# A change to a kernel

A Trainium2 kernel in raw Bass. Each change is traced through the code before it is run; then its result is given, and at the end why.

## The inputs

From the reference program:

~~~python
D_MODEL = 1024
BATCH = 1
SEQ = 1024
DEPTH = 2
N_EVEN = (DEPTH + 1) // 2
N_ODD = DEPTH // 2
DN_ALPHA = (2.0 * DEPTH) ** 0.25
DN_BETA = (8.0 * DEPTH) ** -0.25
RNN_WIDTH = D_MODEL // 2
RNN_HEADS = 8
RNN_HEAD_DIM = RNN_WIDTH // RNN_HEADS
CONV_WIDTH = 4
RG_C = 8.0
MLA_HEADS = 8
MLA_NOPE = 64
MLA_ROPE = 32
MLA_V = 64
MLA_Q_RANK = D_MODEL // 4
MLA_KV_RANK = D_MODEL // 8
MLA_WIDTH = MLA_HEADS * MLA_V
ROPE_THETA = 10000.0
Q_BLOCK = 128
AB_WIDTH = RNN_WIDTH + MLA_WIDTH
AB_IN = RNN_WIDTH + AB_WIDTH + MLA_Q_RANK + MLA_KV_RANK + MLA_ROPE
SSD_INNER = 2 * D_MODEL
SSD_HEAD_DIM = 64
SSD_HEADS = SSD_INNER // SSD_HEAD_DIM
SSD_GROUPS = 4
SSD_STATE = 128
SSD_CHUNK = 128
SSD_CONV_DIM = SSD_INNER + 2 * SSD_GROUPS * SSD_STATE
SSD_IN = SSD_INNER + SSD_CONV_DIM + SSD_HEADS
DEPTH_2 = 1
MIX_WIDTH = D_MODEL
ATTN_WIDTH = MIX_WIDTH // 2
SSM_WIDTH = MIX_WIDTH - ATTN_WIDTH
HEAD_DIM = 64
N_HEADS = ATTN_WIDTH // HEAD_DIM
BLOCK = 128
SSM_GROUP = 16
D_FF = 2816
def setup_inputs(seed=0):
    out = dict(first_inputs(seed))
    for name, value in second_inputs(seed + 1).items():
        if name != "x":
            out[name + "_2"] = value
    return out
def setup_inputs(seed=0):
    import zlib
    import numpy as np
    out = dict(_drawn_inputs(seed))
    spreads = {}
    factors = {'ab_conv_b': 2.693,
     'ab_gate_a_b': 8.0,
     'ab_gate_x_b': 8.0,
     'mla_q_norm': 8.0,
     'mla_kv_norm': 8.0,
     'ssd_conv_b': 4.148,
     'a_re_2': 200.0,
     'b_glu_2': 23.167,
     'ffn2_post_g_2': 3.542,
     'a_im_2': 33.296,
     'log_dt_2': 37.944,
     'b_re_2': 45.32,
     'b_im_2': 46.936,
     'c_re_2': 45.472,
     'c_im_2': 46.256}
    for name, (base, spread) in spreads.items():
        noise = np.random.default_rng([zlib.crc32(name.encode()), seed]).standard_normal(out[name].shape)
        drawn = base * np.exp(spread * noise) if base else spread * noise
        out[name] = __import__('jax').numpy.asarray(drawn.astype(out[name].dtype))
    for name, factor in factors.items():
        out[name] = (out[name] * factor).astype(out[name].dtype)
    return out
~~~

## The kernel

This version passes the check below. Parts that the changes do not touch are left out, as marked.

~~~python
import math
from contextlib import ExitStack
import numpy as np
import concourse.bass as bass
from concourse import mybir
F32 = mybir.dt.float32
F32R = mybir.dt.float32r
I32 = mybir.dt.int32
ALU = mybir.AluOpType
ACT = mybir.ActivationFunctionType
P = 128
SEQ = 1024
D = 1024
KT = D // P
TT = SEQ // P
HALF = 512
RNN = 512
MLA_HEADS, NOPE, ROPE = 8, 64, 32
Q_RANK, KV_RANK = 256, 128
AB_IN = RNN + 1024 + Q_RANK + KV_RANK + ROPE
MLA_SCALE = (NOPE + ROPE) ** -0.5
DN_ALPHA = 4.0 ** 0.25
SSD_INNER, SSD_HEADS, SSD_GROUPS, SSD_P = 2048, 32, 4, 64
HPG = SSD_HEADS // SSD_GROUPS
GW = SSD_INNER // SSD_GROUPS
# ... lines 26 to 29 left out
ATT_HEADS, HD = 8, 64
NEG = -1.0e30
# ... lines 32 to 63 left out
    at = 0
# ... lines 65 to 72 left out
class Steps:
    def __init__(self, eng, sem):
        self.eng, self.sem, self.n, self.i, self.per = eng, sem, 0, None, 0
# ... lines 76 to 79 left out
    def wait(self, mark=None):
        k = self.n if mark is None else mark
        self.eng.wait_ge(self.sem, k if self.i is None else k + self.i * self.per)
    def link(self, ins):
        self(ins)
        self.wait()
    def enter(self, i, per):
        self.i, self.per, self.start = i, per, self.n
    def leave(self, turns):
        assert self.n - self.start == self.per, (self.n - self.start, self.per)
        self.n, self.i = self.start + turns * self.per, None
# ... lines 91 to 94 left out
def _build(nc, ctx, ins, out):
    sems = {}
    def sem(name):
        if name not in sems:
            sems[name] = ctx.enter_context(nc.semaphore(name))
        return sems[name]
    base = 16512
    def at(name, kib, shape, dt=F32):
        return nc.alloc_sbuf_tensor_at(name, shape, dt, offset=base + int(kib * 1024))
# ... lines 104 to 106 left out
    IDENT = at("IDENT", 24, [P, P])
    ONES = at("ONES", 24.5, [P, P])
    GT = at("GT", 25, [P, P])
    LE = at("LE", 25.5, [P, P])
# ... lines 111 to 117 stand in the diff
    ACC = at("ACC", 32, [P, KT, SEQ])
    XH = at("XH", 64, [P, KT, SEQ], F32R)
    XL = at("XL", 96, [P, KT, SEQ], F32R)
    HH = at("HH", 128, [P, KT, SEQ], F32R)
    HL = at("HL", 160, [P, KT, SEQ], F32R)
    T = [at(f"T{k}", 192 + 4 * k, [P, SEQ]) for k in range(3)]
# ... lines 124 to 127 left out
    G = at("G", 128, [P, KT, SEQ])
    Y = at("Y", 160, [P, KT, SEQ])
    RG = [at(f"RG{k}", 64 + 16 * k, [P, 4, SEQ]) for k in range(4)]
    BD = at("BD", 112, [P, 2, 4, P])
    NB = [at(f"NB{k}", 116 + 4 * k, [P, SEQ]) for k in range(3)]
    POSI = at("POSI", 200, [P, SEQ], I32)
    QT = at("QT", 64, [P, 2, SEQ])
# ... lines 135 to 147 stand in the diff
    SYT = at("SYT", 128, [P, TT, GW])
    BT = at("BT", 144, [P, SEQ])
    CT = at("CT", 148, [P, SEQ])
    BTOK = at("BTOK", 152, [P, TT, P])
# ... lines 152 to 154 left out
    XTOK = at("XTOK", 176, [P, TT, GW])
# ... lines 156 to 161 left out
    MQ = at("MQ", 128, [P, 4, SEQ])
    MK = at("MK", 144, [P, 4, SEQ])
    MV = at("MV", 160, [P, TT, 512])
# ... lines 165 to 171 stand in the diff
    GIN = at("GIN", 96, [P, S5_Q, 2, P])
    RMT = at("RMT", 192, [P, S5_Q, S5_N])
# ... lines 174 to 198 left out
    SQP = at("SQP", 156, [P, 2, HALF])
    RP = at("RP", 188, [P, 2, HALF])
    SQQ = [at("SQQ0", 204, [P, HALF]), at("SQQ1", 29.75, [P, HALF])]
    RPRE = T[2]
    PS = [ctx.enter_context(nc.psum_tensor(f"PS{k}", [P, 1024], F32)) for k in range(2)]
    PA = ctx.enter_context(nc.psum_tensor("PA", [P, 1024], F32))
    PB = ctx.enter_context(nc.psum_tensor("PB", [P, 1024], F32))
    XRES = nc.dram_tensor("x_residual", [KT, P, SEQ], F32, kind="Internal").ap()
    CS_D = nc.dram_tensor("ssd_decay_sums", [TT * SSD_HEADS, P], F32, kind="Internal").ap()
# ... lines 208 to 218 left out
    def load_block(sp, b, src, cols=1024, i=None, per=0, kt=KT, view=None):
# ... lines 220 to 222 left out
        for dst, part in (view(WS[:, s]) if view else [(WS[:, s, 0:cols].rearrange("p (k c) -> p k c", k=kt), src)]):
# ... lines 224 to 246 left out
    def half(h):
        return slice(0, SEQ) if h is None else slice(h * HALF, (h + 1) * HALF)
# ... lines 249 to 267 left out
    NORM = {}
# ... lines 269 to 272 left out
    def norm_squares(act, name, x, wait=None, i=None, bufs=T):
        turn, sq0, kts = NORM[name]
# ... lines 275 to 281 left out
    def norm_rstd(act, steps, name, n, eps, i=None, bufs=T):
        turn, sq0, kts = NORM[name]
# ... lines 284 to 286 left out
    def norm_rows(pe, name, i=None, bufs=T):
        turn, sq0, kts = NORM[name]
# ... lines 289 to 298 left out
    def const_pool(pool, st):
# ... lines 300 to 308 left out
        sel = nc.gpsimd.affine_select
        st(sel(out=IDENT[:], in_=IDENT[:], compare_op=ALU.not_equal, fill=1.0, base=0, pattern=[[-1, P]], channel_multiplier=1))
        st(sel(out=CMASK[:], in_=CMASK[:], compare_op=ALU.is_ge, fill=NEG, base=0, pattern=[[-1, P]], channel_multiplier=1))
        st(sel(out=GT[:], in_=ONES[:], compare_op=ALU.is_gt, fill=0.0, base=0, pattern=[[-1, P]], channel_multiplier=1))
        st(sel(out=LE[:], in_=ONES[:], compare_op=ALU.is_ge, fill=0.0, base=0, pattern=[[1, P]], channel_multiplier=-1))
# ... lines 314 to 321 left out
    def vec_loads():
        rows = lambda a: a.rearrange("(k p) -> p k", p=P)
        yield vec("conv_w", 0, 16).rearrange("p (t k) -> p t k", k=4), ins["ab_conv_w"][0].rearrange("k (t p) -> p t k", p=P)
        for name, src in (("conv_b", "ab_conv_b"), ("ga_b", "ab_gate_a_b"), ("gx_b", "ab_gate_x_b"), ("lam", "ab_lambda"),
                          ("qn", "mla_q_norm"), ("kvn", "mla_kv_norm"), ("ln1_g", "ab_ln_g"), ("ln1_b", "ab_ln_b"),
                          ("ln2_g", "ssd_ln_g"), ("ln2_b", "ssd_ln_b"), ("f1_pre", "ffn1_pre_g_2"),
                          ("f1_post", "ffn1_post_g_2"), ("m_pre", "mix_pre_g_2"), ("m_post", "mix_post_g_2"),
                          ("f2_pre", "ffn2_pre_g_2"), ("f2_post", "ffn2_post_g_2"), ("dsk", "d_skip_2"), ("bglu", "b_glu_2")):
# ... lines 330 to 336 left out
        for name, src in (("dtb", "ssd_dt_bias"), ("alog", "ssd_a_log"), ("ssd_d", "ssd_d")):
# ... lines 338 to 343 left out
        for dst, src in vec_loads():
# ... lines 345 to 350 left out
    PAB = (PA, PB)
# ... lines 352 to 411 left out
    def kr_view(ws):
        w = ws.rearrange("p (k c) -> p k c", k=KT)
        c0 = AB_IN - ROPE
        for r in range(4):
            for half in range(2):
                src = c0 + 16 * (half if r % 2 == 0 else 1 - half)
# ... lines 418 to 423 left out
        load_block(sp, KR_BLOCK, None, view=kr_view)
# ... lines 425 to 459 left out
    def conv(st, dst, b, taps, bias, last_sem):
        v, src = nc.vector, PS[b % 2]
        st.link(v.tensor_scalar(dst, src[:], taps(3), bias, ALU.mult, ALU.add))
        for d in range(1, 4):
            i_ = v.scalar_tensor_tensor(dst[:, d:], src[:, :SEQ - d], taps(3 - d), dst[:, d:], ALU.mult, ALU.add)
# ... lines 465 to 516 left out
    def rg_tensor(pe):
# ... lines 518 to 520 left out
        for t in range(4):
            if t:
                pe.wait_ge(RGS, 2 * t)
            for k in range(2):
                for h in range(2):
                    last = nc.tensor.matmul(PAB[k][:, h * HALF:(h + 1) * HALF], BD[:, k, t], Y[:, t, h * HALF:(h + 1) * HALF],
                                            start=True, stop=True)
                last.then_inc(RGP, 1)
    def rg_scalar(act, st):
        for t in range(4):
            for k, (dst, b) in enumerate(((RGR, "ga_b"), (RGI, "gx_b"))):
                act.wait_ge(RGP, 2 * t + k + 1)
                nc.scalar.activation(dst[:, t], PAB[k][:], ACT.Sigmoid, bias=vec(b, t)).then_inc(RGS, 1)
        act.wait_ge(RGS, 8)
        for t in range(4):
            c = SM[:, 264 + t:265 + t]
            nc.scalar.activation(RGAA[:, t], RGR[:, t], ACT.Exp, scale=c).then_inc(RGA, 1)
            act.wait_ge(RGA, 2 * t + 1)
            nc.scalar.activation(RGR[:, t], RGR[:, t], ACT.Tanh, scale=c).then_inc(RGA, 1)
        q_norm_scalar(act, st)
        for t in range(4):
            act.wait_ge(RGW, t + 1)
            nc.scalar.activation(RGR[:, t], RGR[:, t], ACT.Sqrt, scale=-1.0).then_inc(RGM, 1)
        kv_norm_scalar(act, st)
    def rg_vector(dve, st):
        v = nc.vector
        for t in range(4):
# ... lines 548 to 550 left out
            st.link(v.tensor_tensor(RGI[:, t], RGI[:, t], Y[:, t], ALU.mult))
        q_norm_vector(dve, st)
        for t in range(4):
            dve.wait_ge(RGM, t + 1)
            st.link(v.tensor_tensor(RGI[:, t], RGI[:, t], RGR[:, t], ALU.mult))
# ... lines 556 to 662 stand in the diff
    def q_norm_scalar(act, st):
        norm_squares(act, "q", lambda k: Y[:, 4 + k], bufs=LB)
        norm_rstd(act, st, "q", Q_RANK, EPS6, bufs=LB)
    def kv_norm_scalar(act, st):
        act.wait_ge(QN, 2)
        norm_squares(act, "kv", lambda k: Y[:, 6], bufs=LB)
        norm_rstd(act, st, "kv", KV_RANK, EPS6, bufs=LB)
    def q_norm_vector(dve, st):
# ... lines 671 to 674 left out
        for k in range(2):
            nc.vector.scalar_tensor_tensor(Y[:, 4 + k], Y[:, 4 + k], vec("qn", k), NB[2][:], ALU.mult, ALU.mult).then_inc(QN, 1)
# ... lines 677 to 688 stand in the diff
                head_weights(sp, i, s)
    def head_weights(sp, i, s):
        c = (NOPE + ROPE) * 2 * i + (NOPE + ROPE) * s
        sp.dma_start(WUQ[:, s, :, 0:96], w_uq[:, :, bass.ds(c, 96)]).then_inc(WQL[s], 16)
        sp.dma_start(WUQ[:, s, :, 96:112], w_uq[:, :, bass.ds(c + 80, 16)]).then_inc(WQL[s], 16)
        sp.dma_start(WUQ[:, s, :, 112:128], w_uq[:, :, bass.ds(c + 64, 16)]).then_inc(WQL[s], 16)
        sp.dma_start(WK[:, s], w_ukv[:, bass.ds(2 * P * i + P * s, NOPE)]).then_inc(WQL[s], 16)
    def mla_tensor(pe):
        pe.wait_ge(WKVL, 16)
        pe.wait_ge(RGU, 4)
        pe.wait_ge(QN, 3)
        for t in range(TT):
            if t >= 2:
                pe.wait_ge(VCOP, t - 1)
            nc.tensor.matmul(PAB[t % 2][:, 0:HALF].rearrange("p (h c) -> p h c", h=MLA_HEADS), Y[:, 6, t * P:(t + 1) * P],
# ... lines 704 to 710 stand in the diff
                    c = slice(h * HALF, (h + 1) * HALF)
                    for kt in range(2):
                        nc.tensor.matmul(q[:, c], WUQ[:, s, kt], Y[:, 4 + kt, c], start=(kt == 0), stop=(kt == 1))
# ... lines 714 to 732 stand in the diff
            st(v.tensor_copy(KTT[RR, s], Y[RR, 7]))
# ... lines 734 to 742 stand in the diff
                dve.wait_ge(QKC, 2 * i + s + 1)
# ... lines 744 to 762 stand in the diff
    def gate1_lo(dve, k):
        dve.wait_ge(XHI, TT + k + 1)
        nc.vector.tensor_tensor(HL[:, k], T[k % 2][:], HH[:, k].bitcast(F32), ALU.subtract).then_inc(X_OK, 1)
    def gate1_scalar(act):
        for k in range(KT):
            act.wait_ge(GHI, k + 1)
            nc.scalar.activation(HH[:, k], T[k % 2][:], ACT.Copy).then_inc(XHI, 1)
# ... lines 770 to 776 left out
    def acc_vector(dve, st, b0, n=KT):
        for m in range(n):
            b = b0 + m
            dve.wait_ge(BLOCK_DONE[b % 2], times(b))
            nc.vector.tensor_tensor(ACC[:, m], ACC[:, m], PS[b % 2][:], ALU.add).then_inc(PS_READ[b % 2], 1)
# ... lines 782 to 787 left out
    def ln_vector(dve, st, turn, name, g, b_last, split):
# ... lines 789 to 792 left out
        for k in range(2, KT):
            i_ = v.tensor_tensor(T[2][:], T[2][:], ACC[:, k], ALU.add)
# ... lines 795 to 904 left out
    SMASK = sem("ssd_masked")
# ... lines 906 to 915 left out
    def ssd_load(sp, g, kind, j):
        b = SSD_AT[g, kind, j]
        if kind == "out":
            src = w_ssd_out[g * GW:(g + 1) * GW, j * P:(j + 1) * P].rearrange("(k p) c -> p k c", p=P)
# ... lines 920 to 928 left out
    def ssd_load_sums(sp, g, c):
# ... lines 930 to 938 left out
        src = CS_D[r:r + HPG, :].rearrange("h l -> (h l)").unsqueeze(0).broadcast_to([P, HPG * P])
# ... lines 940 to 999 left out
        src = conv_dst(f)
# ... lines 1001 to 1090 left out
        dst = XTOK[:, :, f * P:(f + 1) * P] if f < 4 else BTOK[:]
# ... lines 1092 to 1167 left out
        nc.gpsimd.affine_select(out=d, in_=d, compare_op=ALU.is_ge, fill=NEG, base=0, pattern=[[0, HPG], [1, P]],
                                channel_multiplier=-1).then_inc(SMASK, 1)
# ... lines 1170 to 1213 left out
        dst = RP[:, h] if m == 0 else SQP[:, m % 2]
# ... lines 1215 to 1247 left out
        dst = RPRE[:, c] if k == 0 else SQQ[k % 2][:]
# ... lines 1249 to 1267 left out
        nc.scalar.activation(r, r, ACT.Exp, scale=-0.5).then_inc(Q_RSTD, 1)
# ... lines 1269 to 1376 left out
        for dst, src in parts:
            pool.dma_start(dst, src.rearrange("k p t -> p k t")).then_inc(RESID, 16)
    GATE_SILU, HID_RAW, HIDH, HIDL = (sem(n) for n in ("gate_silu", "hidden_raw", "hidden_hi", "hidden_lo"))
    HID_TURN = FT + FFN_HEAD
    def ffn_sync(sp, b0, w_in, w_out):
        wi = w_in.rearrange("(k p) c -> p k c", p=P)
        b, f0 = b0, 0
# ... lines 1384 to 1388 left out
        for n, nf in enumerate(FFN_PARTS):
# ... lines 1390 to 1394 left out
            if n < 2:
                with sp.Fori(0, KT // 2) as i:
                    for j in range(2):
                        src = w_out[f0 * P:(f0 + nf) * P, bass.ds((i * 2 + j) * P, P)].rearrange("(k p) c -> p k c", p=P)
                        load_block(sp, b + j, src, cols=nf * P, kt=nf, i=i, per=2)
                b += KT
            else:
                for m in range(2 * KT):
                    src = w_out[f0 * P:(f0 + nf) * P, (m % KT) * P:(m % KT + 1) * P].rearrange("(k p) c -> p k c", p=P)
# ... lines 1404 to 1406 left out
    def ffn_tensor(pe, turn, b0):
        u = 2 * turn
        b, f0 = b0, 0
# ... lines 1410 to 1438 left out
    def ffn_scalar(act, st, turn, b0):
        u, b, f0 = 2 * turn, b0, 0
        n0 = HID_TURN * turn
# ... lines 1442 to 1477 left out
    def ffn_vector(dve, turn, b0):
        v = nc.vector
        u, b, f0 = 2 * turn, b0, 0
        n0 = HID_TURN * turn
# ... lines 1482 to 1508 left out
    MVT, MVC = sem("mix_v_turned"), sem("mix_v_copied")
# ... lines 1510 to 1562 left out
    def mix_dst(j):
        return MQ[:, j] if j < 4 else (MK[:, j - 4] if j < 8 else T[j % 2])
    def mix_vector(dve, st):
        tt = nc.vector.tensor_tensor
        for h in range(2):
            dve.wait_ge(Q_RSTD, 2 + h + 1)
            for j in range(MIX_HEAD):
                b, c = mix_block(j, h), half(h)
                dve.wait_ge(BLOCK_DONE[b % 2], times(b))
                tt(mix_dst(j)[:, c], PS[b % 2][:, c], RPRE[:, c], ALU.mult).then_inc(PS_READ[b % 2], 1)
# ... lines 1573 to 1575 left out
        for j in range(16):
            b = mix_block(j)
            if j >= MIX_HEAD:
# ... lines 1579 to 1581 left out
                if j < 12:
                    i_ = tt(mix_dst(j)[:], PS[b % 2][:], RPRE[:], ALU.mult)
                else:
                    i_ = tt(MU[:, j - 12].rearrange("p (j n) -> p n j", j=S5_T), by_place(PS[b % 2][:]), by_place(RPRE[:]), ALU.mult)
                i_.then_inc(PS_READ[b % 2], 1)
                split_lo(dve, b + 2, cols=cols_of(b + 2))
            if 2 <= j < 9:
                s5_powers(dve, st, j - 2)
            if j == 12:
                multiplicity(dve, st)
        dve.wait_ge(SMALL_A, MULT_LN)
        st.link(nc.vector.scalar_tensor_tensor(LOGC[:], PB[:], -NEG, LOGC[:], ALU.mult, ALU.add))
# ... lines 1594 to 1602 stand in the diff
    def multiplicity(dve, st):
        v = nc.vector
        dve.wait_ge(IOTA, 1)
        dve.wait_ge(MVC, 4)
        st.link(v.tensor_scalar(LOGI[:], DISTI[:], 3, None, ALU.bitwise_and))
        st.link(v.tensor_scalar(PA[:], LOGI[:], 0.0, None, ALU.is_equal))
        st.link(v.scalar_tensor_tensor(PA[:], DISTI[:], 512.0, PA[:], ALU.is_le, ALU.mult))
        st.link(v.tensor_scalar(LOGI[:], DISTI[:], 15, None, ALU.bitwise_and))
        st.link(v.tensor_copy(DIST[:], DISTI[:]))
        st.link(v.scalar_tensor_tensor(PB[:], LOGI[:], 0.0, PA[:], ALU.is_equal, ALU.add))
        st.link(v.scalar_tensor_tensor(PA[:], DIST[:], 128.0, PB[:], ALU.is_le, ALU.add))
# ... lines 1614 to 1654 stand in the diff
        "kernel", "kernel_copied", "toeplitz_zero", "toeplitz", "u_stored", "u_loaded", "inputs", "inputs_read", "states", "y",
        "y_copied", "y_stored", "y_skip", "gelu", "z_hi", "z_lo", "glu", "mixed_hi", "mixed_lo"))
    S5YL = [sem(f"s5_y_loaded{h}") for h in range(2)]
    U_D = nc.dram_tensor("s5_u", [512, SEQ], F32, kind="Internal").ap()
    Y_D = nc.dram_tensor("s5_y", [512, SEQ], F32, kind="Internal").ap()
    def slot(k):
        return SM[:, 32 + 16 * k:48 + 16 * k]
# ... lines 1662 to 1664 left out
    def s5_bank(k):
        return (PA, PB, PS[0], PS[1])[k][:].rearrange("p (q m) -> p q m", q=8)
    def s5_parameter_loads(eng):
        eng.wait_ge(SPILLED, 64)
        eng.wait_ge(XLO_OK, 4 * KT)
        ld = lambda d, s: eng.dma_start(d, s, allow_slow_non_contiguous=True).then_inc(S5L, 16)
# ... lines 1671 to 1678 left out
    def s5_inputs_pool(pool, st):
        tt = nc.gpsimd.tensor_tensor
        pool.wait_ge(SMALL_V, S5PW)
        shape = [P, S5_Q, S5_T, S5_CH]
        a = [RPW[:, k].rearrange("p j q -> p q j").unsqueeze(3).broadcast_to(shape) for k in range(2)]
        b = [BB[:, k].unsqueeze(2).broadcast_to(shape) for k in range(2)]
# ... lines 1685 to 1687 left out
            st.link(tt(GTMP[:], y[0], y[1], ALU.mult))
            st.link(tt(out, out, GTMP[:], op))
# ... lines 1690 to 1696 stand in the diff
            eng.dma_start(UG[16 * j:16 * j + 16], u[j]).then_inc(UGL, 16)
        eng.wait_ge(S5GT, 4)
        nc.gpsimd.memset(TOE[:], 0.0).then_inc(S5Z, 1)
        eng.wait_ge(S5Z, 1)
        eng.wait_ge(S5KC, 4)
        for j in range(S5_T):
            eng.dma_start(TOE[16 * j:16 * j + 16, :, 16 * j:], K0S[0:16, :, 0:P - 16 * j]).then_inc(S5TOE, 16)
        y = Y_D.rearrange("(g c) (j n) -> j c g n", c=S5_CH, j=S5_T)
        for h in range(2):
            g = slice(16 * h, 16 * h + 16)
            eng.wait_ge(S5YC, 2 * h + 2)
            for j in range(S5_T):
                eng.dma_start(y[j][:, g], UG[16 * j:16 * j + 16, g]).then_inc(YD, 16)
            eng.wait_ge(YD, 16 * S5_T * (h + 1))
            eng.dma_start(S5Y[:, 2 * h:2 * h + 2], Y_D.rearrange("(i p) t -> p i t", p=P)[:, 2 * h:2 * h + 2]).then_inc(S5YL[h], 16)
# ... lines 1712 to 1719 left out
    def s5_powers(dve, st, part):
# ... lines 1721 to 1723 left out
        if part == 0:
# ... lines 1725 to 1764 left out
    def s5_vector(dve, st):
# ... lines 1766 to 1769 left out
        shape = [P, S5_Q, S5_T + 1, S5_CH]
# ... lines 1771 to 1779 left out
        for _ in range(3):
# ... lines 1781 to 1794 left out
        for h, (pr, pi) in enumerate(((PA, PB), (PS[0], PS[1]))):
# ... lines 1796 to 1806 left out
            part = lambda t, c: t[:, 8 * h:8 * h + 8, c]
# ... lines 1808 to 1828 left out
    def s5_scalar(act, st):
        act.wait_ge(S5CT, 1)
        for r in range(2):
            src = PA[0:64].rearrange("p (k q r c) -> p k q r c", k=2, q=S5_Q, r=2)[:, :, :, r]
            nc.scalar.activation(CC[64 * r:64 * r + 64], src, ACT.Copy).then_inc(S5CC, 1)
        for k in range(4):
            act.wait_ge(S5GT, k + 1)
            nc.scalar.activation(GIN[:, 4 * k:4 * k + 4].rearrange("p q r m -> p (q r m)"), PAB[k % 2][:], ACT.Copy).then_inc(S5GIN, 1)
        for k in range(4):
            act.wait_ge(S5K, k + 1)
            nc.scalar.activation(s5_half(K0S, k)[0:16], s5_bank(k)[0:16], ACT.Copy).then_inc(S5KC, 1)
        for k in range(4):
            act.wait_ge(S5Yp, k + 1)
            nc.scalar.activation(s5_half(UG, k), s5_bank(k), ACT.Copy).then_inc(S5YC, 1)
        for k in range(4):
            act.wait_ge(S5YU, k + 1)
            nc.scalar.activation(by_place(ACC[:, 4 + k]), S5Y[:, k].rearrange("p (j n) -> p n j", j=S5_T), ACT.Gelu_apprx_tanh).then_inc(S5G, 1)
            act.wait_ge(S5G, k + 1)
            nc.scalar.activation(ZH[:, k], ACC[:, 4 + k], ACT.Copy).then_inc(S5ZH, 1)
        for m in range(4):
# ... lines 1849 to 1852 left out
            nc.scalar.activation(T[m % 2][:], PS[b % 2][:], ACT.Sigmoid, bias=vec("bglu", m)).then_inc(PS_READ[b % 2], 1)
            split_hi(act, b + 2, cols=cols_of(b + 2))
        for k in range(KT):
            if k >= 4:
                act.wait_ge(S5GLU, k - 3)
            nc.scalar.activation(XH[:, k], ACC[:, k], ACT.Copy).then_inc(MIXH, 1)
# ... lines 1859 to 1865 stand in the diff
        last.then_inc(S5CT, 1)
        pe.wait_ge(S5CC, 2)
        pe.wait_ge(S5GP, 1)
        for k in range(4):
            if k >= 2:
                pe.wait_ge(S5GIN, k - 1)
            for t in range(8):
                q, ri = 4 * k + t // 2, t % 2
                last = nc.tensor.transpose(PAB[k % 2][:, t * P:(t + 1) * P], GP[:, ri, q], IDENT[:])
# ... lines 1875 to 1877 left out
        for h, pair in enumerate(((PA, PB), (PS[0], PS[1]))):
            for r in range(2):
                rows = slice(64 * r, 64 * r + 64)
                for t in range(8):
                    for ri in range(2):
                        last = nc.tensor.matmul(pair[r][0:16, t * P:(t + 1) * P], BB[rows, ri, 8 * h + t],
                                                CA[rows, ri, 8 * h + t, 0:S5_T].rearrange("p k c -> p (k c)"),
# ... lines 1885 to 1888 left out
        for h, pair in enumerate(((PA, PB), (PS[0], PS[1]))):
            for t in range(8):
                q = 8 * h + t
                for r in range(2):
                    rows = slice(64 * r, 64 * r + 64)
# ... lines 1894 to 1897 left out
        for h, pair in enumerate(((PA, PB), (PS[0], PS[1]))):
            pe.wait_ge(S5V, h + 1)
            for r in range(2):
                rows = slice(64 * r, 64 * r + 64)
# ... lines 1902 to 1959 left out
    def _(sp):
# ... lines 1961 to 1971 left out
    def _(pool):
        st = Steps(pool, sem("pool_steps"))
# ... lines 1974 to 1980 stand in the diff
        tail_pool(pool, 1)
        head_pool(pool, 1)
# ... lines 1983 to 1993 left out
    def _(pe):
# ... lines 1995 to 2013 left out
    def _(act):
        st = Steps(act, sem("act_steps"))
# ... lines 2016 to 2034 left out
    def _(dve):
        st = Steps(dve, sem("dve_steps"))
# ... lines 2037 to 2067 left out
~~~

## The check

Each version is built for the chip and then run in the instruction-level simulator with its race detector on. The run must end, and the outputs must be finite and agree with the reference within bounds. A version can fail by a data race, a semaphore race, a deadlock, NaN or inf, wrong values, a read of memory that it has not written, or a refusal by the build. The simulator fills memory that was never written with NaN and refuses most reads of bytes that still belong to an earlier tile. The race detector takes semaphore waits and drains, with what follows from them, as order. Queue order serves between TensorE's matmuls and transposes, except in the row-tile case below; on another engine it does not order a compute instruction's write after an earlier compute instruction's read, whatever the distance. It also counts as data races, when nothing orders them, two engines on one PSUM bank and 32-partition quadrant, reads included; two matmuls from different row tiles of one tiling mode into one bank and quadrant; and two Pool instructions in which different Q7 cores both read or both write the same 16 partitions, the cores being counted from each operand's start partition. A wait on an engine's compute instruction covers its earlier compute instructions. Most reads of SBUF or PSUM bytes last written under another tensor's name are refused, padding included.

## Change 1, to the kernel above

~~~diff
--- before.py
+++ after.py
@@ -111,7 +111,6 @@
     CMASK = at("CMASK", 26, [P, P])
     VT = at("VT", 26.5, [P, VEC_COLS])
     SM = at("SM", 28.25, [P, 320])
-    GV = at("GV", 29.5, [P, 34])
     EP = at("EP", 29.65625, [P, 24])
     EDX = at("EDX", 29.75, [P, TT, SSD_HEADS])
     CDEC = at("CDEC", 30.75, [P, TT, SSD_HEADS])
@@ -135,13 +134,17 @@
     KTT = at("KTT", 72, [P, 2, SEQ])
     VTOK = at("VTOK", 80, [P, TT, 512])
     PP = at("PP", 96, [P, 2, SEQ])
-    PT = at("PT", 104, [P, 2, SEQ])
-    YTOK = at("YTOK", 112, [P, TT, 512])
+    PT = [at(f"PT{k}", 104 + 8 * k, [P, 2, SEQ]) for k in range(2)]
+    SEL = at("SEL", 124, [16, TT, P])
+    ROWS = at("ROWS", 206.5, [16, P])
+    SUMS = at("SUMS", 29.5, [P, 32])
+    YFIRST = at("YFIRST", 29.75, [P, HALF])
     WUQ = at("WUQ", 204, [P, 2, 2, P])
     WUKV = at("WUKV", 200, [P, 1024])
     WK = at("WK", 206, [P, 2, NOPE])
     COS = at("COS", 192, [P, SEQ])
     SIN = at("SIN", 196, [P, SEQ])
+    BIAS = at("BIAS", 200, [P, SEQ])
     YGH = at("YGH", 176, [P, 4, SEQ], F32R)
     YGL = at("YGL", 144, [P, 4, SEQ], F32R)
     XST = at("XST", 128, [P, 4, SEQ])
@@ -165,7 +168,7 @@
     MU = at("MU", 176, [P, 4, SEQ])
     DIST = at("DIST", 192, [P, SEQ])
     LOGC = at("LOGC", 196, [P, SEQ])
-    BIAS = at("BIAS", 200, [P, SEQ])
+    DBIAS = at("DBIAS", 64, [P, 4, SEQ])
     UG = at("UG", 64, [P, S5_GROUPS, P])
     GP = at("GP", 80, [P, 2, S5_Q, P])
     TOE = at("TOE", 80, [P, S5_GROUPS, P])
@@ -556,107 +559,181 @@
             v.tensor_tensor_scan(Y[:, t], RGAA[:, t], RGI[:, t], 0.0, ALU.mult, ALU.add).then_inc(RGU, 1)
         kv_norm_vector(dve, st)
     class Attention:
-        def __init__(self, name, keys, scale, turn):
-            self.keys, self.scale, self.n0, self.f0 = keys, scale, 64 * turn, 4 * turn
-            self.scored, self.neg_max, self.probs = (sem(f"{name}_{what}") for what in ("scored", "neg_max", "probs"))
-            self.probs_turned, self.probs_t = (sem(f"{name}_{what}") for what in ("probs_turned", "probs_t"))
-            self.weighted, self.out_read = (sem(f"{name}_{what}") for what in ("weighted", "out_read"))
-            self.out_turned, self.out_copied = (sem(f"{name}_{what}") for what in ("out_turned", "out_copied"))
-        def queries(self, s):
-            return QT[0:self.keys, s] if self.keys != HD else QT[HD * s:HD * s + HD, 0]
-        def key_tile(self, s):
-            return KTT[0:self.keys, s] if self.keys != HD else KTT[HD * s:HD * s + HD, 0]
-        def tensor(self, pe, i, values):
-            n = 16 * i + self.n0
-            for j in range(18):
-                if j < 17:
-                    for q in ([0, 1] if j == 0 else [j + 1]):
-                        if q > 15:
-                            continue
-                        s, qb = divmod(q, TT)
-                        if q >= 2:
-                            pe.wait_ge(self.probs, n + q - 1)
-                        for c in range(0, qb + 1, 4):
-                            m = min(4, qb + 1 - c)
-                            last = nc.tensor.matmul(PS[q % 2][:, c * P:(c + m) * P], self.queries(s)[:, qb * P:(qb + 1) * P],
-                                                    self.key_tile(s)[:, c * P:(c + m) * P], start=True, stop=True)
-                        last.then_inc(self.scored, 1)
-                if j < 16:
-                    pe.wait_ge(self.probs, n + j + 1)
-                    if j:
-                        pe.wait_ge(self.probs_t, n + j)
-                    for kb in range(j % TT + 1):
-                        last = nc.tensor.transpose(PA[:, kb * P:(kb + 1) * P], PP[:, j % 2, kb * P:(kb + 1) * P], IDENT[:])
-                    last.then_inc(self.probs_turned, 1)
-                if 1 <= j < 17:
-                    q = j - 1
-                    pe.wait_ge(self.probs_t, n + q + 1)
-                    if q >= 2:
-                        pe.wait_ge(self.out_read, n + q - 1)
-                    for kb in range(q % TT + 1):
-                        last = nc.tensor.matmul(PB[:, (q % 2) * HALF:(q % 2) * HALF + 2 * HD], PT[:, q % 2, kb * P:(kb + 1) * P],
-                                                values(kb, i), start=(kb == 0), stop=(kb == q % TT))
-                    last.then_inc(self.weighted, 1)
-        def scalar(self, act, i):
-            n = 16 * i + self.n0
-            for j in range(17):
-                if j < 16:
-                    qb = j % TT
-                    act.wait_ge(self.neg_max, n + j + 1)
-                    if j >= 2:
-                        act.wait_ge(self.probs_turned, n + j - 1)
-                    if j >= 4:
-                        act.wait_ge(self.out_read, n + j - 3)
-                    nc.scalar.activation(PP[:, j % 2, 0:(qb + 1) * P], PS[j % 2][:, 0:(qb + 1) * P], ACT.Exp,
-                                         bias=SM[:, 8 + j % 4:9 + j % 4], scale=self.scale,
-                                         accum_out=SM[:, 16 + j % 4:17 + j % 4]).then_inc(self.probs, 1)
-                if j:
-                    q = j - 1
-                    act.wait_ge(self.probs_turned, n + q + 1)
-                    if q >= 2:
-                        act.wait_ge(self.weighted, n + q - 1)
-                    w = (q % TT + 1) * P
-                    nc.scalar.activation(PT[:, q % 2, 0:w], PA[:, 0:w], ACT.Copy).then_inc(self.probs_t, 1)
-        def vector(self, dve, st, i, head):
-            n = 16 * i + self.n0
-            v = nc.vector
-            for j in range(18):
-                if j < 16:
-                    s, qb = divmod(j, TT)
-                    if qb == 0:
-                        head(s)
-                    if j >= 4:
-                        dve.wait_ge(self.probs, n + j - 3)
-                    dve.wait_ge(self.scored, n + j + 1)
-                    st(v.memset(SM[:, 31:32], 0.0))
-                    w = (qb + 1) * P
-                    st.link(v.tensor_tensor_reduce(PS[j % 2][:, 0:w], PS[j % 2][:, 0:w], BIAS[:, SEQ - w:], 1.0, NEG, ALU.add,
-                                                   ALU.max, SM[:, j % 4:j % 4 + 1]))
-                    v.tensor_scalar(SM[:, 8 + j % 4:9 + j % 4], SM[:, j % 4:j % 4 + 1], -self.scale, None,
-                                    ALU.mult).then_inc(self.neg_max, 1)
-                if j >= 2:
-                    q = j - 2
-                    s, qb = divmod(q, TT)
-                    dve.wait_ge(self.weighted, n + q + 1)
-                    st.link(v.reciprocal(SM[:, 24 + q % 4:25 + q % 4], SM[:, 16 + q % 4:17 + q % 4]))
-                    v.tensor_scalar(YTOK[:, qb, bass.ds(2 * HD * i + HD * s, HD)], PB[:, (q % 2) * HALF + HD * s:(q % 2) * HALF + HD * s + HD],
-                                    SM[:, 24 + q % 4:25 + q % 4], None, ALU.mult).then_inc(self.out_read, 1)
-        def turn_tensor(self, pe):
-            pe.wait_ge(self.out_read, self.n0 + 64)
-            for f in range(4):
-                if f >= 2:
-                    pe.wait_ge(self.out_copied, self.f0 + f - 1)
-                for t in range(TT):
-                    last = nc.tensor.transpose(PAB[f % 2][:, t * P:(t + 1) * P], YTOK[:, t, f * P:(f + 1) * P], IDENT[:])
-                last.then_inc(self.out_turned, 1)
-        def turn_vector(self, dve, dst):
-            for f in range(4):
-                dve.wait_ge(self.out_turned, self.f0 + f + 1)
-                nc.vector.tensor_copy(dst(f), PAB[f % 2][:]).then_inc(self.out_copied, 1)
+        def __init__(self, turn, queries, keys, values, bias, first, dst):
+            self.u0, self.g0 = 32 * turn, 4 * turn
+            self.queries, self.keys, self.values, self.bias, self.first, self.dst = queries, keys, values, bias, first, dst
+        def chunks(self, u):
+            p, qb = divmod(u, TT)
+            return 12 * p + (qb if qb < 4 else 2 * qb - 4)
+        def score_cols(self, qb):
+            a = HALF if qb in (1, 3) else 0
+            return slice(a, a + (qb + 1) * P)
+        def scores(self, pe, v):
+            u, (p, qb) = self.u0 + v, divmod(v, TT)
+            need = 2 * u if qb == 0 or qb >= 4 else 2 * u - 2
+            if need > 0:
+                pe.wait_ge(PROBS, need)
+            a = self.score_cols(qb).start
+            for c in range(0, qb + 1, 4):
+                m = min(4, qb + 1 - c)
+                for s in range(2):
+                    last = nc.tensor.matmul(PS[s][:, a + c * P:a + (c + m) * P], self.queries(p, s)[:, qb * P:(qb + 1) * P],
+                                            self.keys(p, s)[:, c * P:(c + m) * P], start=True, stop=True)
+            last.then_inc(SCORED, 1)
+        def turn(self, pe, v, s, c):
+            u, qb = self.u0 + v, v % TT
+            if c == 0:
+                pe.wait_ge(PROBS, 2 * u + s + 1)
+            if self.chunks(u) + c:
+                pe.wait_ge(TCOPIED[s], self.chunks(u) + c)
+            for kb in range(4 * c, min(4 * c + 4, qb + 1)):
+                last = nc.tensor.transpose(PA[:, s * HALF + (kb - 4 * c) * P:s * HALF + (kb - 4 * c + 1) * P],
+                                           PP[:, s, kb * P:(kb + 1) * P], IDENT[:])
+            last.then_inc(TURNED[s], 1)
+        def weigh(self, pe, v):
+            u, (p, qb) = self.u0 + v, divmod(v, TT)
+            for s in range(2):
+                pe.wait_ge(TCOPIED[s], self.chunks(u + 1))
+            if qb % 4 == 0 and u:
+                pe.wait_ge(OUT_READ, u // 4)
+            for kb in range(qb + 1):
+                for s in range(2):
+                    last = nc.tensor.matmul(PB[HD * s:HD * s + HD, HALF + (qb % 4) * P:HALF + (qb % 4 + 1) * P], self.values(p, s, kb),
+                                            PT[u % 2][:, s, kb * P:(kb + 1) * P], start=(kb == 0), stop=(kb == qb))
+            last.then_inc(WEIGHTED, 1)
+        def norm_turn(self, pe, p):
+            g = self.g0 + p
+            pe.wait_ge(NORM_R, g + 1)
+            if g:
+                pe.wait_ge(NORM_Y, 2 * g)
+            nc.tensor.transpose(PB[0:16, 0:P], SUMS[:, 16 * (g % 2):16 * (g % 2) + 16], IDENT[:]).then_inc(NORM_T, 1)
+        def norm_spread(self, pe, p, h):
+            g = self.g0 + p
+            if h == 0:
+                pe.wait_ge(NORM_C, g + 1)
+            else:
+                pe.wait_ge(NORM_Y, 2 * g + 1)
+            for t in range(4):
+                last = nc.tensor.matmul(PB[:, t * P:(t + 1) * P], SEL[:, 4 * h + t], ROWS[:], start=True, stop=True)
+            last.then_inc(NORM_B, 1)
+        def tensor(self, pe, v0, v1):
+            for v in range(v0, v1 + 2):
+                if v < v1:
+                    self.scores(pe, v)
+                t = v - 1 if v0 < v <= v1 else None
+                if t is not None:
+                    self.turn(pe, t, 0, 0)
+                    self.turn(pe, t, 1, 0)
+                    if t % TT >= 4:
+                        self.turn(pe, t, 0, 1)
+                if v >= v0 + 2:
+                    self.weigh(pe, v - 2)
+                if t is not None and t % TT >= 4:
+                    self.turn(pe, t, 1, 1)
+                p, k = v // TT - 1, v % TT
+                if p >= 0 and v < v1 and k in (2, 3, 4):
+                    self.norm_tensor(pe, p, k - 2)
+        def norm_tensor(self, pe, p, part):
+            if part == 0:
+                self.norm_turn(pe, p)
+            else:
+                self.norm_spread(pe, p, part - 1)
+        def copy_out(self, eng, v, s, c):
+            u, qb = self.u0 + v, v % TT
+            eng.wait_ge(TURNED[s], self.chunks(u) + c + 1)
+            if u >= 2:
+                eng.wait_ge(WEIGHTED, u - 1)
+            w = (min(4 * c + 4, qb + 1) - 4 * c) * P
+            dst, src = PT[u % 2][:, s, c * HALF:c * HALF + w], PA[:, s * HALF:s * HALF + w]
+            i_ = nc.scalar.activation(dst, src, ACT.Copy) if s == 0 else nc.vector.tensor_copy(dst, src)
+            i_.then_inc(TCOPIED[s], 1)
+        def scalar(self, act, v0, v1):
+            for v in range(v0, v1 + 1):
+                if v > v0:
+                    for c in range(1 if (v - 1) % TT < 4 else 2):
+                        self.copy_out(act, v - 1, 0, c)
+                if v == v1:
+                    break
+                u, (p, qb) = self.u0 + v, divmod(v, TT)
+                w, col = self.score_cols(qb), 16 * (p % 2) + 2 * qb
+                if qb == 0 and self.g0 + p >= 2:
+                    act.wait_ge(NORM_T, self.g0 + p - 1)
+                for s in range(2):
+                    act.wait_ge(NEG_MAX, 2 * u + s + 1)
+                    if self.chunks(u):
+                        act.wait_ge(TURNED[s], self.chunks(u))
+                    k = 8 + 2 * (u % 2) + s
+                    nc.scalar.activation(PP[:, s, 0:(qb + 1) * P], PS[s][:, w], ACT.Exp, bias=SM[:, k:k + 1], scale=self.scale,
+                                         accum_out=SUMS[:, col + s:col + s + 1]).then_inc(PROBS, 1)
+        def vector(self, dve, st, v0, v1):
+            tv = nc.vector
+            for v in range(v0, v1 + 2):
+                if v < v1:
+                    u, (p, qb) = self.u0 + v, divmod(v, TT)
+                    w = self.score_cols(qb)
+                    dve.wait_ge(SCORED, u + 1)
+                    for s in range(2):
+                        if u >= 2:
+                            dve.wait_ge(PROBS, 2 * u - 3 + s)
+                        k = 2 * (u % 2) + s
+                        st(tv.memset(SM[:, 31:32], 0.0))
+                        st.link(tv.tensor_tensor_reduce(PS[s][:, w], PS[s][:, w], self.bias(p, s)[:, SEQ - (qb + 1) * P:], 1.0, NEG,
+                                                        ALU.add, ALU.max, SM[:, k:k + 1]))
+                        tv.tensor_scalar(SM[:, 8 + k:9 + k], SM[:, k:k + 1], -self.scale, None, ALU.mult).then_inc(NEG_MAX, 1)
+                if v0 < v <= v1:
+                    for c in range(1 if (v - 1) % TT < 4 else 2):
+                        self.copy_out(dve, v - 1, 1, c)
+                if v >= v0 + 2 and (v - 2) % 4 == 3:
+                    self.read_out(dve, v - 2)
+                p, k = v // TT - 1, v % TT
+                if p >= 0 and v < v1 and k in (2, 3, 4):
+                    self.norm_vector(dve, p, k - 2)
+                self.between(dve, st, v)
+        def between(self, dve, st, v):
+            pass
+        def read_out(self, dve, v):
+            u, p, h = self.u0 + v, v // TT, (v % TT) // 4
+            dve.wait_ge(WEIGHTED, u + 1)
+            d = self.first(p) if h == 0 else self.dst(p, 1)
+            src = PB[:, HALF:]
+            if len(d.shape) == 3:
+                src = src.rearrange("p (t c) -> p t c", t=4)
+            nc.vector.tensor_copy(d, src).then_inc(OUT_READ, 1)
+            if h == 1:
+                g = self.g0 + p
+                dve.wait_ge(PROBS, 2 * u + 2)
+                r = SUMS[:, 16 * (g % 2):16 * (g % 2) + 16]
+                nc.vector.reciprocal(r, r).then_inc(NORM_R, 1)
+        def norm_vector(self, dve, p, part):
+            g = self.g0 + p
+            if part == 0:
+                dve.wait_ge(NORM_T, g + 1)
+                nc.vector.tensor_copy(ROWS[:], PB[0:16, 0:P]).then_inc(NORM_C, 1)
+                return
+            h = part - 1
+            dve.wait_ge(NORM_B, 2 * g + part)
+            dve.wait_ge(OUT_READ, 2 * g + part)
+            src, d, r = self.first(p) if h == 0 else self.dst(p, 1), self.dst(p, h), PB[:, 0:HALF]
+            if len(d.shape) == 3:
+                r = r.rearrange("p (t c) -> p t c", t=4)
+                src = src if len(src.shape) == 3 else src.rearrange("p (t c) -> p t c", t=4)
+            nc.vector.tensor_tensor(d, src, r, ALU.mult).then_inc(NORM_Y, 1)
+    SCORED, NEG_MAX, PROBS, WEIGHTED, OUT_READ = (sem("attention_" + n) for n in ("scored", "neg_max", "probs", "weighted", "out_read"))
+    TURNED, TCOPIED = ([sem(f"attention_{n}{s}") for s in range(2)] for n in ("turned", "copied"))
+    NORM_R, NORM_T, NORM_C, NORM_B, NORM_Y = (sem("attention_norm_" + n) for n in ("inverse", "turned", "rows", "spread", "applied"))
+    SELECT = sem("selector_ready")
+    def select_pool(pool, st):
+        st.link(nc.gpsimd.memset(SEL[:], 0.0))
+        sel = SEL[:].rearrange("p t (s c) -> p t s c", s=2)
+        nc.gpsimd.affine_select(out=sel, in_=sel, compare_op=ALU.not_equal, fill=1.0, base=0, pattern=[[-2, TT], [-1, 2], [0, HD]],
+                                channel_multiplier=1).then_inc(SELECT, 1)
     QN = sem("latents_normed")
     WQL = [sem(f"head_weights{s}") for s in range(2)]
     WKVL, VPROD, VCOP, QKP, QKC, QKR = (sem(n) for n in ("w_ukv_loaded", "v_products", "v_copied", "qk_products", "qk_copied", "qk_rotated"))
-    mla = Attention("attention", NOPE + ROPE, MLA_SCALE, 0)
+    ycols = lambda p, h: VTOK[:, 4 * h:4 * h + 4, p * P:(p + 1) * P]
+    mla = Attention(0, lambda p, s: QT[0:NOPE + ROPE, s], lambda p, s: KTT[0:NOPE + ROPE, s],
+                    lambda p, s, kb: VTOK[:, kb, p * P + HD * s:p * P + HD * s + HD], lambda p, s: BIAS, lambda p: YFIRST[:], ycols)
+    mla.scale = MLA_SCALE
     w_uq = ins["mla_w_uq"][0].rearrange("(k p) c -> p k c", p=P)
     w_ukv = ins["mla_w_ukv"][0]
     LB = (NB[1], NB[2])
@@ -677,12 +754,14 @@
     def kv_norm_vector(dve, st):
         dve.wait_ge(RSTD, 2)
         nc.vector.scalar_tensor_tensor(Y[:, 6], Y[:, 6], vec("kvn"), NB[2][:], ALU.mult, ALU.mult).then_inc(QN, 1)
-    def mla_loads(sp):
+    def mla_loads(sp, st):
         sp.wait_ge(PS_READ[1], 8)
         sp.dma_start(WUKV[:], w_ukv).then_inc(WKVL, 16)
         sp.wait_ge(SMALL_A, TRIG)
         for s in range(2):
             head_weights(sp, 0, s)
+        sp.wait_ge(QN, 3)
+        select_pool(sp, st)
         with sp.Fori(1, MLA_HEADS // 2) as i:
             sp.wait_ge(QKP, 2 * i)
             for s in range(2):
@@ -704,7 +783,10 @@
                              WUKV[:].rearrange("p (h c) -> p h c", h=MLA_HEADS)[:, :, NOPE:], start=True,
                              stop=True).then_inc(VPROD, 1)
         pe.wait_ge(VCOP, TT)
-        with pe.Fori(0, MLA_HEADS // 2) as i:
+        for i in range(MLA_HEADS // 2):
+            if i:
+                pe.wait_ge(OUT_READ, 2 * i)
+                pe.wait_ge(NORM_Y, 2 * i - 2)
             for s, (q, k) in enumerate(((PA, PB), (PS[0], PS[1]))):
                 pe.wait_ge(WQL[s], 64 * i + 64)
                 for h in range(2):
@@ -714,19 +796,21 @@
                     last = nc.tensor.matmul(k[0:NOPE, c], WK[:, s], Y[:, 6, c], start=True, stop=True)
                 last.then_inc(QKP, 1)
             pe.wait_ge(QKR, 2 * i + 2)
-            mla.tensor(pe, i, lambda kb, i: VTOK[:, kb, bass.ds(2 * HD * i, 2 * HD)])
-            pe.wait_ge(mla.out_read, 16 * i + 16)
-        mla.turn_tensor(pe)
+            if i == 0:
+                pe.wait_ge(SELECT, 1)
+            mla.tensor(pe, TT * i, TT * i + TT)
+        for part in range(3):
+            mla.norm_tensor(pe, 3, part)
     def mla_scalar(act):
         for t in range(TT):
             act.wait_ge(VPROD, t + 1)
             nc.scalar.activation(VTOK[:, t], PAB[t % 2][:, 0:HALF], ACT.Copy).then_inc(VCOP, 1)
-        with act.Fori(0, MLA_HEADS // 2) as i:
+        for i in range(MLA_HEADS // 2):
             for s, (q, k) in enumerate(((PA, PB), (PS[0], PS[1]))):
                 act.wait_ge(QKP, 2 * i + s + 1)
                 nc.scalar.activation(QT[0:NOPE, s], q[0:NOPE], ACT.Copy)
                 nc.scalar.activation(PP[RR, s], q[RS_], ACT.Copy).then_inc(QKC, 1)
-            mla.scalar(act, i)
+            mla.scalar(act, TT * i, TT * i + TT)
     def mla_vector(dve, st):
         v = nc.vector
         for s in range(2):
@@ -734,9 +818,7 @@
         dve.wait_ge(VPROD, TT)
         st(v.memset(BIAS[:, 0:SEQ - P], 0.0))
         st.link(v.tensor_copy(BIAS[:, SEQ - P:], CMASK[:]))
-        PER = 2 * 3 + 16 * 3
-        with dve.Fori(0, MLA_HEADS // 2) as i:
-            st.enter(i, PER)
+        for i in range(MLA_HEADS // 2):
             for s, (q, k) in enumerate(((PA, PB), (PS[0], PS[1]))):
                 dve.wait_ge(QKP, 2 * i + s + 1)
                 st(v.tensor_copy(KTT[0:NOPE, s], k[0:NOPE]))
@@ -744,19 +826,23 @@
                 st(v.tensor_tensor(QT[RR, s], q[RR], COS[RR], ALU.mult))
                 st.link(v.tensor_tensor(PP[RR, s], PP[RR, s], SIN[RR], ALU.mult))
                 v.tensor_tensor(QT[RR, s], QT[RR, s], PP[RR, s], ALU.add).then_inc(QKR, 1)
-            mla.vector(dve, st, i, lambda s: None)
-            st.leave(MLA_HEADS // 2)
-        mla.turn_vector(dve, lambda f: Y[:, 4 + f])
+            mla.vector(dve, st, TT * i, TT * i + TT)
+        for part in range(3):
+            mla.norm_vector(dve, 3, part)
     GHI = sem("gated")
     def gate1_vector(dve, st):
         for k in range(KT):
-            if k >= 4:
-                dve.wait_ge(mla.out_copied, k - 3)
+            if k == 4:
+                dve.wait_ge(NORM_Y, 8)
             elif k == 0:
                 dve.wait_ge(RGU, 4)
             if k >= 2:
                 dve.wait_ge(X_OK, TT + k - 1)
-            nc.vector.tensor_tensor(T[k % 2][:], Y[:, k], G[:, k], ALU.mult).then_inc(GHI, 1)
+            if k < 4:
+                nc.vector.tensor_tensor(T[k % 2][:], Y[:, k], G[:, k], ALU.mult).then_inc(GHI, 1)
+            else:
+                by_tile = lambda t: t.rearrange("p (t c) -> p t c", t=TT)
+                nc.vector.tensor_tensor(by_tile(T[k % 2][:]), VTOK[:, :, (k - 4) * P:(k - 3) * P], by_tile(G[:, k]), ALU.mult).then_inc(GHI, 1)
             if k:
                 gate1_lo(dve, k - 1)
         gate1_lo(dve, KT - 1)
@@ -1594,9 +1680,12 @@
         st(nc.vector.tensor_scalar(LOGC[:], LOGC[:], 1.0 / DIL_SCALE, None, ALU.mult))
     DISTI = at("DISTI", 192, [P, SEQ], I32)
     LOGI = at("LOGI", 196, [P, SEQ], I32)
-    IOTA, PAIR = sem("distances"), sem("pair_ready")
+    IOTA = sem("distances")
     DIL_SCALE = HD ** -0.5
-    dil = Attention("attention", HD, DIL_SCALE, 1)
+    dil = Attention(1, lambda p, s: MQ[HD * s:HD * s + HD, p], lambda p, s: MK[HD * s:HD * s + HD, p],
+                    lambda p, s, kb: MV[:, kb, p * P + HD * s:p * P + HD * s + HD],
+                    lambda p, s: DBIAS[:, (2 * p + s) % 4], lambda p: ACC[:, p, half(0)], lambda p, h: ACC[:, p, half(h)])
+    dil.scale = DIL_SCALE
     def dist_pool(pool):
         pool.wait_ge(MVT, 4)
         nc.gpsimd.iota(DISTI[:], pattern=[[-1, SEQ]], base=SEQ - P, channel_multiplier=1).then_inc(IOTA, 1)
@@ -1614,41 +1703,38 @@
         st.link(v.scalar_tensor_tensor(PB[:], DIST[:], 0.0, PA[:], ALU.is_ge, ALU.mult))
         st.link(v.tensor_scalar(PA[:], PB[:], 1.0, None, ALU.max))
         v.tensor_scalar(PB[:], PB[:], 1.0, -1.0, ALU.min, ALU.add).then_inc(SMALL_V, 1)
-    def pair_pool(pool, i, static):
-        for dst, src in ((QT, MQ), (KTT, MK)):
-            nc.gpsimd.tensor_copy(dst[:, 0], src[:, i] if static else src[:, bass.ds(i, 1)].rearrange("p a t -> p (a t)")).then_inc(PAIR, 1)
     def dil_pool(pool, st):
         for b in (mix_block(14), mix_block(15)):
             pool.wait_ge(PS_READ[b % 2], times(b))
-        pair_pool(pool, 0, True)
+        select_pool(pool, st)
         s5_inputs_pool(pool, st)
-        with pool.Fori(1, ATT_HEADS // 2) as i:
-            pool.wait_ge(dil.scored, 16 * i + 64)
-            pool.wait_ge(PAIR, 2)
-            pair_pool(pool, i, False)
     def dil_tensor(pe):
         for b in (mix_block(14), mix_block(15)):
             pe.wait_ge(PS_READ[b % 2], times(b))
-        with pe.Fori(0, ATT_HEADS // 2) as i:
-            pe.wait_ge(PAIR, 2 * i + 2)
-            dil.tensor(pe, i, lambda kb, i: MV[:, kb, bass.ds(2 * HD * i, 2 * HD)])
-        dil.turn_tensor(pe)
+        pe.wait_ge(MVC, 4)
+        pe.wait_ge(SELECT, 2)
+        dil.tensor(pe, 0, 32)
+        for part in range(3):
+            dil.norm_tensor(pe, 3, part)
     def dil_scalar(act):
-        with act.Fori(0, ATT_HEADS // 2) as i:
-            dil.scalar(act, i)
+        dil.scalar(act, 0, 32)
+    def dil_bias(st, p, s):
+        st.link(nc.vector.scalar_tensor_tensor(DBIAS[:, (2 * p + s) % 4], DIST[:], -(0.5 ** (2 * p + s + 1)) / DIL_SCALE, LOGC[:],
+                                               ALU.mult, ALU.add))
+    def dil_between(dve, st, v):
+        p, k = divmod(v, TT)
+        if p < 3 and k in (1, 2):
+            dil_bias(st, p + 1, k - 1)
+        if v == 4:
+            dve.wait_ge(S5GP, 1)
+    dil.between = dil_between
     def dil_vector(dve, st):
-        v = nc.vector
-        st(v.memset(EP[:, 2:3], -0.5 / DIL_SCALE))
-        st.wait()
-        with dve.Fori(0, ATT_HEADS // 2) as i:
-            st.enter(i, 2 * 2 + 16 * 3)
-            def head(s):
-                st.link(v.scalar_tensor_tensor(BIAS[:], DIST[:], EP[:, 2:3], LOGC[:], ALU.mult, ALU.add))
-                st.link(v.tensor_scalar(EP[:, 2:3], EP[:, 2:3], 0.5, None, ALU.mult))
-            dil.vector(dve, st, i, head)
-            st.leave(ATT_HEADS // 2)
+        for s in range(2):
+            dil_bias(st, 0, s)
         dve.wait_ge(SPILLED, 64)
-        dil.turn_vector(dve, lambda f: ACC[:, f])
+        dil.vector(dve, st, 0, 32)
+        for part in range(3):
+            dil.norm_vector(dve, 3, part)
     (S5L, S5CT, S5CC, S5GP, S5GT, S5GIN, S5CA, S5K, S5KC, S5Z, S5TOE, UD, UGL, S5S, S5ROT, S5V, S5Yp, S5YC,
      YD, S5YU, S5G, S5ZH, S5ZL, S5GLU, MIXH, MIXL) = (sem("s5_" + n) for n in (
         "parameters", "c_turned", "c_ready", "g_ready", "g_turned", "g_copied", "ca_ready",
@@ -1690,7 +1776,8 @@
         nc.gpsimd.tensor_copy(EP[:, 4:5], EP[:, 0:1]).then_inc(S5GP, 1)
     def s5_loads(eng):
         eng.dma_start(U_D.rearrange("(i p) t -> p i t", p=P), MU[:]).then_inc(UD, 16)
-        eng.wait_ge(dil.out_read, 128)
+        eng.wait_ge(WEIGHTED, 64)
+        eng.wait_ge(OUT_READ, 16)
         eng.wait_ge(UD, 16)
         u = U_D.rearrange("(g c) (j n) -> j c g n", c=S5_CH, j=S5_T)
         for j in range(S5_T):
@@ -1859,7 +1946,7 @@
         tail_scalar(act, st, 2)
     def s5_tensor(pe):
         pe.wait_ge(S5L, 16 * 8)
-        pe.wait_ge(dil.out_copied, 8)
+        pe.wait_ge(NORM_Y, 16)
         for k in range(2):
             for t in range(4):
                 last = nc.tensor.transpose(PA[0:64, (4 * k + t) * P:(4 * k + t + 1) * P], CN[:, k, t], IDENT[:])
@@ -1974,7 +2061,7 @@
         const_pool(pool, st)
         rg_pool(pool)
         rg_loads(pool)
-        mla_loads(pool)
+        mla_loads(pool, st)
         ssd_pool(pool)
         ln2_pool(pool)
         reload_pool(pool, 1, B_MIX - 2 * KT - 1)
~~~

### Trace

1. Hunks in order.
- Layout: `GV` goes. `PT` becomes two tiles (104, 112). New are `SEL` (124), `ROWS` (206.5), `SUMS` (29.5) and `YFIRST` (29.75). `BIAS` keeps offset 200, and `DBIAS` takes 64..80.
- `Attention`: rewritten around both heads of a pair. Scores go to `PS[s]`, turns to the bank of `PA` chosen by s, weighted sums to the upper bank of `PB`, norm work to the lower bank. Semaphores `SCORED`..`NORM_Y` are shared by both uses.
- MLA: `mla_loads` adds `select_pool`; the PE, ACT and DVE loops are unrolled; outputs land in `VTOK`. `gate1_vector` reads `VTOK` for k>=4.
- `dil`: queries and keys come straight from `MQ`/`MK`, biases from `DBIAS`. The Pool copies, the `EP` memset and its `st.wait()` go, and outputs go to `ACC` directly.
- S5: waits become `WEIGHTED` 64, `OUT_READ` 16 and `NORM_Y` 16. The pool program passes `st`.

2. Space. `SUMS` takes 128 bytes, 29.5..29.625, below `EP`. `YFIRST` takes 2 KiB, 29.75..31.75, sharing bytes with `EDX`/`CDEC`, which belong to the later SSD phase. `WK` ends at 206.5 and `ROWS` covers 206.5..207. `PT[1]` covers 112..120 and `SEL` 124..128, both inside the old `YTOK` bytes. Whether a left-out line still names `GV` cannot be seen.

3. Does `SEL` overwrite live `NB[2]`? `select_pool` in MLA follows `sp.wait_ge(QN, 3)`, whose third increment is on the final visible read of `NB[2]`. Its pattern selects i = 2t+s, and `SUMS` columns are 2*qb+s, so the row layout agrees. The memset is linked before the select, and PE waits on `SELECT`.

4. PSUM scores. qb=0 uses columns 0..127 (lower bank), qb=1 512..767 (upper), qb=2 0..383, qb=3 512..1023, and qb=4 both banks. For qb=1..3, need = 2u-2, so unit u-2, the last user of that bank, has been exponentiated. For qb=0 and qb>=4, need = 2u. At u=32 PE asks `PROBS` 64, the MLA total. Row tiles of K=64 in dil write different tensors `PS[0]` and `PS[1]`. No conflict.

5. Turns and copies. `chunks` gives 0,1,2,3,4,6,8,10, then 12 for the next pair; at u=32 it is 48, and MLA leaves each `TCOPIED[s]` at 4*12=48. The s=0 bank of `PA` is read by ACT, the s=1 bank by DVE. Overwriting `PT[u%2]` waits `WEIGHTED` u-1, so unit u-2 was consumed. Exp overwrites `PP[:, s]` after `TURNED[s]` chunks(u). These close.

6. Is there a cycle? At a middle trip v=5, `scores` needs exps of 4, which need turns of 3 from PE trip 4. `turn(4,0,1)` needs ACT's first copy, at the start of ACT trip 5. `weigh(3)` needs DVE's copy of 3, in DVE trip 4. `turn(4,1,1)` needs DVE's first copy of 4, after scores 5, already issued. The last trips drain units v1-2 and v1-1. No cycle.

7. Weighted sums. s=0 and s=1 use partitions 0..63 and 64..127 of one bank: different quadrants, so interleaved groups do not clear each other's bits (the Trainium skill, on PSUM, states zero regions per bank and quadrant). `weigh` at u=4 waits `OUT_READ` 1. Output is features by queries, matching `ycols` and the gate's reading. Pair p's V columns are overwritten only after `WEIGHTED` for its qb=7, except the first half, still later.

8. Norm. `norm_turn` g waits `NORM_R` g+1 and `NORM_Y` 2g. Spread 0 waits `NORM_C`, spread 1 waits `NORM_Y` 2g+1. `YFIRST` is read at k=3 and rewritten at k=5, with DVE's wait on `NORM_B` 2g+2 between, which follows PE's wait for `NORM_Y` 2g+1. `SUMS` reuse at g=2 waits `NORM_T` 1. MLA ends at `NORM_Y` 8, and `gate1_vector` asks 8 at k=4. Values are right.

9. Between MLA pairs, PE waits `OUT_READ` 2i and `NORM_Y` 2i-2, which free `PB`'s upper and lower banks. `PA` and `PS` are covered by the `TCOPIED` and `PROBS` waits PE already made.

10. Early `ACC` writes. `dve.wait_ge(SPILLED, 64)` now precedes `dil.vector`, and trip 4 waits `S5GP` before the first `read_out` in trip 5. The placement of the Pool scratch is left out. `UG` overwrites `DBIAS` only after `OUT_READ` 16, after every bias read.

11. Removed waits on DVE at the start of dil. The old `dil_vector` began with `st(v.memset(EP[:, 2:3], ...))` and `st.wait()`. The preceding part, `mix_vector`, ends with `st(nc.vector.tensor_scalar(LOGC[:], LOGC[:], 1.0 / DIL_SCALE, None, ALU.mult))`: it is `st`, not `st.link`. Does the plain call wait? `link` is `self(ins)` followed by `self.wait()`, so the wait belongs to `link`. The old `st.wait()` asked for n, covering the `LOGC` scaling as well as the memset.

12. New order: scaling of `LOGC` (number n, no wait), then `dil_vector` calls `dil_bias(st, 0, 0)`, whose `scalar_tensor_tensor` reads `LOGC[:]` at once. `st.link` waits only after that instruction. `dve.wait_ge(SPILLED, 64)` comes after both biases. So no printed wait lies between the write and the read of 196..200. Does the queue order it? The Trainium skill's VectorE page says the pipeline drain does not make a same-engine read-after-write safe. The DVE program body is left out, so a wait between the two calls cannot be excluded, but none is printed.

13. Other bias calls: `dil_bias` for pairs 1..3 runs after many linked steps. `DIST` was written in `multiplicity` by a linked step. Rewriting slots 0 and 1 for pair 2 at v=9,10 follows waits covering pair 0's reduces. Only the first bias is exposed.

14. Weighing. Counts, banks and values of the new attention close. The unordered write and read of `LOGC` is fixed in the instruction stream and does not depend on timing. The forecast is a data race on `LOGC` between the final scaling in `mix_vector` and the first `dil_bias`, met before any wrong output could be compared.

Verdict before the run: it fails with a data race (chance of passing: 14 in 100).

### Result

The version failed with a data race.

~~~text
RaceCondition: Single-core race (core 0)
READ(LOGC_127) without proper synchronization with prior op WRITE(LOGC_127) which is DVE instruction #1417, but this READ is only synchronized with DVE instructions through #1416.
Prior Instruction I-18864 : DVE TensorScalarPtr wait:S[dve_steps]>=499 out=[dt.float32@LOGC_127_set:[[1024, 128], [1, 1024]]] in=[dt.float32@LOGC_127_set:[[1024, 128], [1, 1024]], 8] op0=AluOpType.mult reverse0=False op1=AluOpType.bypass reverse1=False apply_transpose=False is_tensor_scalar_addr=False is_scalar_tensor_tensor=False is_tensor_tensor_scan=False negate_second_output=False  update:S[dve_steps]++1
Current Instruction I-18865 : DVE TensorScalarPtr out=[dt.float32@DBIAS_128_set:[[4096, 128], [1, 1024]]] in=[dt.float32@DIST_126_set:[[1024, 128], [1, 1024]], -4, dt.float32@LOGC_127_set:[[1024, 128], [1, 1024]]] op0=AluOpType.mult reverse0=False op1=AluOpType.add reverse1=False apply_transpose=False is_tensor_scalar_addr=False is_scalar_tensor_tensor=True is_tensor_tensor_scan=False negate_second_output=False  update:S[dve_steps]++1
~~~

## Trying a fix

Steps 11 and 12 found it: WRITE(LOGC_127), DVE #1417, starts after dve_steps 499 and itself counts 500, while the DBIAS_128 instruction reading LOGC_127 is ordered only through #1416. The repair can supply the wait for 500; linking the scaling gives it where the value is made.

~~~diff
--- before.py
+++ after.py
@@ -1678,5 +1678,5 @@
         dve.wait_ge(SMALL_A, MULT_LN)
         st.link(nc.vector.scalar_tensor_tensor(LOGC[:], PB[:], -NEG, LOGC[:], ALU.mult, ALU.add))
-        st(nc.vector.tensor_scalar(LOGC[:], LOGC[:], 1.0 / DIL_SCALE, None, ALU.mult))
+        st.link(nc.vector.tensor_scalar(LOGC[:], LOGC[:], 1.0 / DIL_SCALE, None, ALU.mult))
     DISTI = at("DISTI", 192, [P, SEQ], I32)
     LOGI = at("LOGI", 196, [P, SEQ], I32)
~~~

The linked scaling finishes before either opening `dil_bias` reads `LOGC`. `link` adds a wait but no increment, so no step count or space moves, and the scaling depends on nothing later, so no cycle arises. The remaining risk is a fault hidden behind this one: the second attention use, its early `ACC` writes beside left-out Pool scratch, or wrong values. The printed counts for `PROBS`, `TCOPIED`, `NORM_Y` and `S5GP` close, so a pass is expected. Chance of passing: 85 in 100.

The patched version passed the check.

The run confirms that one link is enough for this check; the patched version was not run on a chip. The patch cures the fault: a completion wait now stands between the write of `LOGC` and its first read. The next DVE instruction reads that result, so the wait adds no order beyond what the read needs, and the whole change stays. An `st.wait()` at the head of `dil_vector`, before the bias calls, is another place to mend.

## Why change 1 failed

The deciding rule is in the check: waits and drains, with what follows from them, count as order. DVE queue order alone does not serve a read after a write. Before the change, the bare `st.wait()` after the `EP` memset protected the equally unlinked scaling.

The stale reads that the Trainium skill's VectorE page measured were of a `[P,1]` scalar operand and of a tile's tail. Here 1024 columns are read from the start, a case those measurements do not include, so harm on a chip is unclear (not run).

The trace in hindsight. The forecast was right, and for the real cause. Steps 11 and 12 decided it, and they hold.

Step 12 rested on a left-out DVE program body. The message settles that doubt, since the two instructions carry neighbouring ids and no wait on the read covers the write. Step 2 left open whether a hidden line still names `GV`, and step 10 left open where the Pool scratch lies. The patched version builds and passes, so neither fails this check. Step 13's claim that only the first bias is exposed fits that pass, because one link suffices.

To carry over. When a change removes a wait, alone or with the instruction before it, list every earlier unlinked `st(...)` which the wait also covered. Then check that every later access that conflicts with one of them, here the VectorE read of `LOGC`, is still ordered after it by another wait or drain, directly or through what follows from one.
